# A change to a kernel

A Trainium2 kernel in raw Bass. Each change is traced through the code before it is run; then its result is given, and at the end why.

## The inputs

From the reference program:

~~~python
D_MODEL = 1024
BATCH = 1
SEQ = 256
DEPTH = 2
N_MIXERS = 2
N_A = (DEPTH + 1) // 2
N_B = DEPTH // 2
SSM_EXPAND = 2
D_INNER = SSM_EXPAND * D_MODEL
SSM_HEAD_DIM = 64
SSM_HEADS = D_INNER // SSM_HEAD_DIM
SSM_GROUPS = 8
SSM_HPG = SSM_HEADS // SSM_GROUPS
SSM_STATE = 128
CONV_K = 4
CONV_DIM = D_INNER + 2 * SSM_GROUPS * SSM_STATE
SSM_IN_DIM = D_INNER + CONV_DIM + SSM_HEADS
NORM_GROUP = D_INNER // SSM_GROUPS
CHUNK = 128
DT_MIN = 0.001
DT_MAX = 0.1
MLA_HEADS = 16
Q_LORA = 384
KV_LORA = 256
QK_NOPE = 64
QK_ROPE = 32
V_DIM = 64
QK_DIM = QK_NOPE + QK_ROPE
MLA_IN_DIM = Q_LORA + KV_LORA + QK_ROPE
ROPE_THETA = 10000.0
Q_BLOCK = 128
D_FF = 2816
EPS = 1e-6
DEPTH_2 = 1
CHUNK_2 = 64
MLSTM_HEADS = 4
MLSTM_HD = D_MODEL // MLSTM_HEADS
MLSTM_W = MLSTM_HEADS * MLSTM_HD
DIFF_HEADS = 8
DIFF_HD = D_MODEL // (2 * DIFF_HEADS)
DIFF_W = DIFF_HEADS * 2 * DIFF_HD
RET_HEADS = 4
RET_HD = D_MODEL // RET_HEADS
RET_W = RET_HEADS * RET_HD
N_IN = sum(IN_SIZES)
def setup_inputs(seed=0):
    out = dict(first_inputs(seed))
    for name, value in second_inputs(seed + 1).items():
        if name != "x":
            out[name + "_2"] = value
    return out
def setup_inputs(seed=0):
    import zlib
    import numpy as np
    out = dict(_drawn_inputs(seed))
    spreads = {}
    factors = {'mla_q_a_norm': 6.337,
     'mla_q_norm': 6.525,
     'mla_k_norm': 6.452,
     'diff_lambda_2': 5.429,
     'diff_subln_2': 2.903}
    for name, (base, spread) in spreads.items():
        noise = np.random.default_rng([zlib.crc32(name.encode()), seed]).standard_normal(out[name].shape)
        drawn = base * np.exp(spread * noise) if base else spread * noise
        out[name] = __import__('jax').numpy.asarray(drawn.astype(out[name].dtype))
    for name, factor in factors.items():
        out[name] = (out[name] * factor).astype(out[name].dtype)
    return out
~~~

## The kernel

This version passes the check below. Parts that the changes do not touch are left out, as marked.

~~~python
import math
from contextlib import ExitStack
import numpy as np
import concourse.bass as bass
from concourse import mybir
FP32 = mybir.dt.float32
FP32R = mybir.dt.float32r
I32 = mybir.dt.int32
ALU = mybir.AluOpType
ACT = mybir.ActivationFunctionType
AX = mybir.AxisListType
P = 128
SEQ = 256
NT = SEQ // P
DM = 1024
KD = DM // P
EPS = 1e-6
# ... lines 18 to 20 left out
SLOTS = 3
BLK = 2048
# ... lines 23 to 26 left out
CONV_K = 4
MH, QL, KVL, DN, DR, DV = 16, 384, 256, 64, 32, 64
DQ = DN + DR
HR = DR // 2
# ... lines 31 to 33 left out
LH, LD = 4, 256
LDV = LD + 1
DH, DHD = 8, 64
# ... lines 37 to 44 left out
LINE = 512
# ... lines 46 to 56 left out
class Chain:
    def __init__(self, eng, sem):
        self.eng, self.sem, self.n = eng, sem, 0
    def mark(self, ins):
        ins.then_inc(self.sem, 1)
        self.n += 1
    def wait(self):
        self.eng.wait_ge(self.sem, self.n)
    def link(self, ins):
        self.mark(ins)
        self.wait()
def build(nc, x, positions, norm_w, ffn_w_gate, ffn_w_up, ffn_w_down, ssm_w_in, ssm_conv_w,
# ... lines 69 to 73 left out
    with ctx:
# ... lines 75 to 119 left out
        N = {}
# ... lines 121 to 167 left out
        NB = len(blocks)
        raw = [sb(f"raw{s}", [P, BLK], align=LINE) for s in range(SLOTS)]
        whi = [sb(f"whi{s}", [P, BLK], FP32R, align=LINE) for s in range(SLOTS)]
        wlo = [sb(f"wlo{s}", [P, BLK], FP32R, align=LINE) for s in range(SLOTS)]
        raw_loaded = [sem(f"raw_loaded{s}") for s in range(SLOTS)]
        hi_done, lo_done, block_used = sem("hi_done"), sem("lo_done"), sem("block_used")
        xs_ = sb("x_sb", [P, NT, DM])
        xn = sb("xn", [P, NT, DM])
# ... lines 176 to 198 left out
        PS = ctx.enter_context(nc.psum_tensor("PS", [P, 8, 512], FP32))
        psD = PS[:, 0:4, :]
# ... lines 201 to 205 left out
        pe_own, act_own, dve_own, pool_own = (sem(f"{e}_own") for e in ("pe", "act", "dve", "pool"))
# ... lines 207 to 213 left out
        var = sb("var", [P, NT])
        rstd = sb("rstd", [P, NT])
# ... lines 216 to 220 left out
        F, S_N, S_X = sems("ffn", F_NAMES), sems("norm", N_NAMES), sems("scaled", S_NAMES)
        quarter_done, x_added = sem("quarter_done"), sem("x_added")
        BY_HALF = [(0, 0), (1, 0), (0, 1), (1, 1)]
        BY_TILE = [(0, 0), (0, 1), (1, 0), (1, 1)]
# ... lines 225 to 231 left out
        def load_block(sp, b, n, it=0):
            if n >= SLOTS or not isinstance(it, int):
                sp.wait_ge(lo_done, n + 1 - SLOTS + SLOTS * it)
            for place, src in b.loads:
                sp.dma_start(place(raw[n % SLOTS]), src).then_inc(raw_loaded[n % SLOTS], 16)
        def split_hi(act, n, it=0):
            s, size = n % SLOTS, blocks[n].size
            act.wait_ge(raw_loaded[s], 32 * (n // SLOTS + 1) + 32 * it)
            if n >= SLOTS or not isinstance(it, int):
                act.wait_ge(block_used, n + 1 - SLOTS + SLOTS * it)
            act.activation(whi[s][:, 0:size], raw[s][:, 0:size], ACT.Copy).then_inc(hi_done, 1)
        def split_lo(dve, n, it=0):
            s, size = n % SLOTS, blocks[n].size
            dve.wait_ge(hi_done, n + 1 + SLOTS * it)
            dve.tensor_tensor(wlo[s][:, 0:size], raw[s][:, 0:size], whi[s][:, 0:size].bitcast(FP32),
                              ALU.subtract).then_inc(lo_done, 1)
        def wait_block(pe, n, it=0):
            pe.wait_ge(lo_done, n + 1 + SLOTS * it)
        def wait_high(pe, n, it=0):
            pe.wait_ge(hi_done, n + 1 + SLOTS * it)
# ... lines 252 to 255 left out
        def by_high(pe, o, lh, ll, rh, start):
            pe.matmul(o, lh, rh, start=start, stop=False)
            pe.matmul(o, ll, rh, start=False, stop=False)
        def mul_rows(pe, n, it, k0, nk, width, banks, first, last, Xh=XTh, Xl=XTl, ready=None, part=None):
            s, part = n % SLOTS, part or range(nk)
            wait_high(pe, n, it)
            for k in part:
                if ready is not None:
                    pe.wait_ge(*ready(k0 + k))
                sl = slice(k * width, (k + 1) * width)
                for t in range(NT):
                    ts_ = slice(t * P, (t + 1) * P)
                    by_high(pe, banks[t], Xh[:, k0 + k, ts_], Xl[:, k0 + k, ts_], whi[s][:, sl], first and k == 0)
            wait_block(pe, n, it)
            for k in part:
                sl = slice(k * width, (k + 1) * width)
                for t in range(NT):
                    m = pe.matmul(banks[t], Xh[:, k0 + k, t * P:(t + 1) * P], wlo[s][:, sl], start=False,
                                  stop=last and k == nk - 1)
            if part[-1] == nk - 1:
                m.then_inc(block_used, 1)
            return m
        def mul_out_part(pe, n, lefts, t, k, first, last, bank=lambda t, c: psD[:, 2 * t + c, :], halves=(0, 1)):
            s, (lh, ll) = n % SLOTS, lefts[k]
            for c in halves:
# ... lines 281 to 286 stand in the diff
                for c in range(2):
                    for k in range(2):
                        for t in range(NT):
                            m = mul_out_part(pe, n, lefts, t, k, first, last, bank, (c,))
                    m.then_inc(*((by_half, 1) if c == 0 else (block_used, 1)))
                return m
            s = n % SLOTS
            wait_high(pe, n, it)
            for k in range(2):
                for t in range(NT):
                    for c in range(2):
                        sl = slice(k * DM + c * 512, k * DM + (c + 1) * 512)
                        by_high(pe, bank(t, c), lefts[k][0](t), lefts[k][1](t), whi[s][:, sl], first and k == 0)
            wait_block(pe, n, it)
            for k in range(2):
                for t in range(NT):
                    for c in range(2):
                        sl = slice(k * DM + c * 512, k * DM + (c + 1) * 512)
                        m = pe.matmul(bank(t, c), lefts[k][0](t), wlo[s][:, sl], start=False, stop=last and k == 1)
            m.then_inc(block_used, 1)
            return m
        def last_product(pe, n, lefts, order, norm=None):
            wait_block(pe, n)
            for q, (t, c) in enumerate(order):
# ... lines 311 to 314 left out
                m.then_inc(*((quarter_done, 1) if q < 3 else (block_used, 1)))
# ... lines 316 to 322 left out
        def mul_features(pe, n, bank, it=0):
# ... lines 324 to 332 left out
            m.then_inc(block_used, 1)
# ... lines 334 to 460 left out
        GATE, UP = PS[:, 6:8, :], PS[:, 4:6, :]
# ... lines 462 to 513 left out
        def ffn_dve(dve, i, at, norm):
# ... lines 515 to 524 left out
            def gated(j, ready, free=None, up=UP):
                if free is not None:
                    dve.wait_ge(F["al_done"], free)
                dve.wait_ge(block_used, ready)
                dve.tensor_reduce(out=ff_a[:, :, :], in_=halves_of(up), axis=AX.X, op=ALU.add)\
                   .then_inc(F["up_summed"], 1)
                dve.wait_ge(F["silu_done"], f0 + j + 1)
                dve.wait_ge(F["up_summed"], f0 + j + 1)
                dve.tensor_tensor(flat(ff_a), flat(ff_a), flat(ff_s), ALU.mult).then_inc(F["a_done"], 1)
# ... lines 534 to 557 left out
        def hi_upto(act, at, n):
            while at.n <= min(n, NB - 1):
                split_hi(act, at.n)
                at.n += 1
        def lo_upto(dve, at, n):
            while at.n <= min(n, NB - 1):
                split_lo(dve, at.n)
                at.n += 1
# ... lines 566 to 596 left out
        def norm_act(act, i, col, Xh=XTh):
            S = S_N
# ... lines 599 to 608 left out
        def start_act(act, at):
            S, half = S_N, BLK // 2
# ... lines 611 to 625 left out
        def start_dve(dve, at):
            half = BLK // 2
# ... lines 628 to 638 left out
        def variance(dve, i):
            dve.wait_ge(S_N["sq_done"], NT * (i + 1))
            dve.tensor_scalar(var[:, :], stat[:, :], 1.0 / DM, EPS, ALU.mult, ALU.add).then_inc(S_N["var_done"], 1)
        def rstd_tables(dve, i):
            dve.wait_ge(S_N["rstd_done"], i + 1)
            dve.tensor_scalar(rstd_half[:, :], rstd[:, :], 0.5, None, ALU.mult).then_inc(S_N["half_done"], 1)
# ... lines 645 to 648 left out
        def x_low(dve, i, col, c, Xh=XTh, Xl=XTl):
# ... lines 650 to 654 left out
        def norm_dve(dve, i, col, add, at=None, upto=None, Xh=XTh, Xl=XTl):
            for q in range(3):
                add(q)
            x_low(dve, i, col, 0, Xh, Xl)
            add(3)
            if upto is not None:
                lo_upto(dve, at, upto)
            variance(dve, i)
            if upto is not None:
                rstd_tables(dve, i)
            x_low(dve, i, col, 1, Xh, Xl)
            if upto is None:
                rstd_tables(dve, i)
# ... lines 668 to 684 left out
            for k in range(KD):
                act.wait_ge(S_X["scaled_done"], s0 + k + 1)
                act.activation(XTh[:, k, :], scaled_x(i, k), ACT.Copy).then_inc(S_X["h_done"], 1)
# ... lines 688 to 695 stand in the diff
                        k = 2 * b + c
# ... lines 697 to 721 stand in the diff
        ang = sb("ang", [P, NT, HR])
        turns = sb("turns", [P, NT, HR])
        trig = sb("trig", [P, 2, NT, HR])
# ... lines 725 to 773 left out
        A = sems("ssm", "in xb e dq dt dta dtN coln acc tap silu turned nat z b masked e_done m dx y y_read yz sq var r gs "
# ... lines 775 to 783 left out
        def ssm_pe(pe):
# ... lines 785 to 885 left out
            for g in range(SSM_G):
# ... lines 887 to 889 left out
                left = [(lambda t, k=k: gTh[:, k, t * P:(t + 1) * P], lambda t, k=k: gTl[:, k, t * P:(t + 1) * P])
# ... lines 891 to 895 left out
        def conv_act(act, S, i, n, tiles, taps, bias, prev):
            if n is not None:
# ... lines 898 to 900 left out
                for c in range(2):
                    m = act.activation(conv_acc[:, i % 2, c, :], features(i)[:, c, :], ACT.Identity,
                                       scale=taps(tiles[c], CONV_K - 1), bias=bias(tiles[c]))
# ... lines 904 to 921 left out
        def ssm_act(act, at):
# ... lines 923 to 956 left out
            def high(g):
                act.wait_ge(A["gt"], g + 1)
                for c in range(2):
                    k = 2 * g + c
                    act.activation(gTh[:, k, :], psG[:, g % 2, c * SEQ:(c + 1) * SEQ], ACT.Copy,
                                   scale=cols[0][:, 112 + k:113 + k]).then_inc(A["gh"], 1)
# ... lines 963 to 1150 left out
        def mla_tables_pool(pool, own):
# ... lines 1152 to 1159 left out
            pool.affine_select(out=notyet[:, 2 * P:TRI], in_=notyet[:, 2 * P:TRI], compare_op=ALU.is_ge, fill=-BIG,
                               base=0, pattern=[[-1, P]], channel_multiplier=1).then_inc(M["mask"], 1)
# ... lines 1162 to 1204 left out
        def mla_pe(pe):
# ... lines 1206 to 1215 left out
            def q_part(g, part):
                mul_rows(pe, N[f"q{g}"], 0, 0, 3, 4 * DQ, [Q_BANKS[g][:, t, 0:4 * DQ] for t in range(NT)], True, True,
                         Xh=cTh, Xl=cTl, ready=lambda k: (M["cl"], k + 1), part=part)
            def kv_part(g, part):
                mul_rows(pe, N[f"kv{g}"], 0, 3, 2, 4 * (DN + DV), [KV_BANKS[g][:, t, :] for t in range(NT)], True, True,
                         Xh=cTh, Xl=cTl, ready=lambda k: (M["cl"], k + 1), part=part)
            def turn_heads(kind, g, half, bank):
# ... lines 1223 to 1230 left out
                src = k_of(g) if kind == "k" else q_of(g)
# ... lines 1232 to 1344 left out
        def mla_act(act, at):
# ... lines 1346 to 1377 left out
            def turned(kind, g, half, bank):
# ... lines 1379 to 1381 left out
                act.activation(dst[:, h:h + 2, :], PS[0:DQ, bank, :].rearrange("p (h n) -> p h n", h=2), ACT.Copy,
                               scale=q_gain[:, 0:1] if kind == "q" else 1.0).then_inc(M["tc"], 1)
# ... lines 1384 to 1456 left out
        def mla_dve(dve, at, own):
# ... lines 1458 to 1460 left out
            dve.tensor_scalar(mvar[:, 0, :], mss[:, 0, :], 1.0 / QL, EPS, ALU.mult, ALU.add).then_inc(M["var"], 1)
# ... lines 1462 to 1500 left out
            dve.tensor_scalar(mvar[:, 2, :], mss[:, 2, :], 1.0 / DR, EPS, ALU.mult, ALU.add).then_inc(M["var"], 1)
# ... lines 1502 to 1539 left out
            def out_done(g):
                hs = slice(4 * g, 4 * g + 4)
# ... lines 1542 to 1546 left out
            for h in range(MH + 2):
                if h < MH:
# ... lines 1549 to 1551 left out
                    for t, sl in enumerate((slice(0, P), slice(P, TRI))):
                        m = dve.tensor_tensor_reduce(out=sS[:, h % 2, sl], in0=psG[:, 0, sl], in1=notyet[:, sl],
                                                     scale=1.0, scalar=-3.0e38, op0=ALU.add, op1=ALU.max,
                                                     accum_out=mx[:, h % 2, t:t + 1])
                    own.link(m)
                    dve.tensor_scalar(nmx[:, h % 2, :], mx[:, h % 2, :], -DQ ** -0.5, None, ALU.mult).then_inc(M["nm"], 1)
# ... lines 1558 to 1597 left out
        def mla_pool(pool, own):
            half = neghalf[:, 0:1]
# ... lines 1600 to 1651 left out
        Y = sb("Y", [P, NT, DM], where=b2)
        GT = sb("GT", [P, NT, DM], where=b2)
        HTh = sb("HTh", [P, KD, SEQ], FP32R, where=b2, align=LINE)
        HTl = sb("HTl", [P, KD, SEQ], FP32R, where=b2, align=LINE)
        gain_row = sb("gain_row", [P, DM], where=b2)
# ... lines 1657 to 1671 left out
        zss = sb("zss", [P, NT, 2], where=b2)
        zvar = sb("zvar", [P, NT, 2], where=b2)
# ... lines 1674 to 1677 left out
        with ExitStack() as sub:
# ... lines 1679 to 1681 left out
            AWT = sb("AWT", [P, TRI], where=sub)
            RV = sb("RV", [P, NT, DM], where=sub)
        b2.close()
        later = notyet
# ... lines 1686 to 1696 stand in the diff
                pe.wait_ge(*wait(pair))
            mul_rows(pe, n0 + k, 0, 4 * h, 4, 512, [psD[:, 2 * pair + t, :] for t in range(NT)], h == 0, h == 1)
        def scores_T(pe, h):
# ... lines 1700 to 1725 left out
        def b2_pe(pe):
# ... lines 1727 to 1731 left out
            for i in range(8):
                if i >= 3:
                    pe.wait_ge(B["tap"], max(i - 3, 1))
                if i == 3:
                    pe.wait_ge(B["cp"], 1)
                if i:
                    mul_features(pe, N["mqk"] + i, psD[:, FEATURE_BANK[i % 4], :])
                if i == 7:
                    pe.wait_ge(B["gr"], 1)
# ... lines 1741 to 1747 left out
            mul_rows(pe, N["mv_rest"], 0, 0, 4, 512, [psD[:, b, :] for b in (1, 2)], True, False)
            mul_rows(pe, N["mv_rest"] + 1, 0, 4, 4, 512, [psD[:, b, :] for b in (1, 2)], False, True)
            pe.wait_ge(B["silu"], 8)
            pe.wait_ge(B["gcol"], 1)
            for h in range(LH):
# ... lines 1753 to 1757 left out
                half_chunk(pe, N["mo"], h, lambda q: (B["cp"], 2))
                pe.wait_ge(B["W"], h + 1)
                pe.wait_ge(B["cp"], 2)
                pe.wait_ge(B["vone"], 1)
# ... lines 1762 to 1773 stand in the diff
                if i >= 4:
                    pe.wait_ge(B["fcp"], i - 3)
                mul_pairs(pe, N["dqk"] + i, pair_banks(i))
            def diff_scores(h):
                if h:
                    pe.wait_ge(B["dm"], h)
                for c in range(2):
                    ps = slice(c * DHD, (c + 1) * DHD)
# ... lines 1782 to 1787 stand in the diff
                if c == 0:
                    pe.wait_ge(B["fcp"], 8)
                    diff_scores(0)
            for h in range(DH + 2):
# ... lines 1792 to 1797 stand in the diff
                    pe.wait_ge(B["atc"], g + 1)
                    if g:
                        pe.wait_ge(B["h"], LH + g)
# ... lines 1801 to 1803 left out
                    pe.matmul(psS[:, P:2 * P], AWT[:, 2 * P:TRI], v[:, 1, :], start=False, stop=True).then_inc(B["o"], 1)
                if 1 <= h <= DH:
                    pe.wait_ge(B["aw"], h)
# ... lines 1807 to 1816 stand in the diff
                if i >= 4:
                    pe.wait_ge(B["fcp"], 8 + i - 3)
                mul_pairs(pe, N["rqk"] + i, pair_banks(i))
            for h in range(LH):
# ... lines 1821 to 1823 left out
                scores_T(pe, h).then_inc(B["s"], 1)
                half_chunk(pe, N["rg"], h, lambda q: (B["fcp"], 15 + q))
                pe.wait_ge(B["W"], LH + h + 1)
# ... lines 1827 to 1840 stand in the diff
        def values_act(act, at, n, dst):
            for c in range(2):
                hi_upto(act, at, n + 2 * c + 3)
                act.wait_ge(block_used, n + 2 * c + 2)
                act.activation(dst(c), PS[:, 2 * c:2 * c + 2, :] if dst(c).shape[-1] == 512 else
                               PS[:, 2 * c:2 * c + 2, :].rearrange("p t (h n) -> p t h n", h=2), ACT.Copy)\
                   .then_inc(B["cp"], 1)
        def gate_act(act, at, n, c, func, free):
            hi_upto(act, at, n + 2 * c + 3)
            act.wait_ge(block_used, n + 2 * c + 2)
            if free is not None:
                act.wait_ge(*free)
            act.activation(GT[:, :, c * 512:(c + 1) * 512], PS[:, 2 * c:2 * c + 2, :], func).then_inc(B["gev"], 1)
# ... lines 1854 to 1868 left out
        def features_dve(dve, at, n):
            for i in range(8):
                lo_upto(dve, at, n + i + 2)
                dve.wait_ge(block_used, n + i + 1)
                dve.tensor_reduce(out=QK[:, 2 * i:2 * i + 2, :], in_=pair_banks(i).rearrange("p c (h n) -> p c n h", h=2),
                                  axis=AX.X, op=ALU.add).then_inc(B["fcp"], 1)
        def retention_values(act, c):
            act.wait_ge(block_used, N["rv"] + 4 * c + 2)
            act.activation(RV[:, :, c * 512:(c + 1) * 512], PS[:, 2:4, :], ACT.Copy).then_inc(B["cp"], 1)
        def b2_act(act, at):
# ... lines 1879 to 1883 left out
            act.wait_ge(block_used, N["mv"] + 2)
            for t in range(NT):
                m = act.activation(Vh[:, t, 0:2, 0:LD], psG[:, t, :].rearrange("p (h n) -> p h n", h=2), ACT.Copy,
                                   scale=rstd[:, t:t + 1])
            m.then_inc(B["cp"], 1)
            hi_upto(act, at, N["if"] + 2)
            n = N["mqk"]
            for i in range(9):
                hi_upto(act, at, n + i + 2)
                if i == 1:
                    act.wait_ge(B["x0"], 1)
                    act.activation(grow[:, G_E, :], grow[:, G_Q, :], ACT.Exp, scale=-1.0).then_inc(B["e"], 1)
# ... lines 1896 to 1898 left out
                if i == 6:
                    act.wait_ge(B["gr"], 1)
                    act.activation(grow[:, G_LN, :], grow[:, G_Q, :], ACT.Exp, scale=-1.0).then_inc(B["e"], 1)
                    act.wait_ge(B["lam"], 1)
                    act.activation(lsum[:, :], lsum[:, :], ACT.Exp).then_inc(B["lam"], 1)
                conv_act(act, B, i, (n + i if i else N["mqk0"]) if i < 8 else None, (2 * i, 2 * i + 1), b2_taps,
                         lambda ct: 0.0, QK[:, 2 * (i - 1):2 * i, :] if i else None)
            hi_upto(act, at, N["mv_rest"] + 3)
            act.wait_ge(block_used, N["mv_rest"] + 2)
            act.activation(Vh[:, :, 2:4, 0:LD], PS[:, 1:3, :].rearrange("p t (h n) -> p t h n", h=2), ACT.Copy)\
               .then_inc(B["cp"], 1)
            for h in range(LH):
                hi_upto(act, at, N["mo"] + h + 2)
                act.wait_ge(B["seg"], h + 1)
                act.activation(gate_w[:, :], gate_w[:, :], ACT.Exp, scale=-1.0).then_inc(B["w"], 1)
# ... lines 1914 to 1922 stand in the diff
            for h in range(DH + 1):
                hi_upto(act, at, filled(h))
                if h < DH:
                    act.wait_ge(B["nm"], h + 1)
                    for t, sl in enumerate((slice(0, P), slice(P, TRI))):
                        for c in range(2):
                            act.activation(U[:, h % 2, c, sl], U[:, h % 2, c, sl], ACT.Exp, scale=DHD ** -0.5,
                                           bias=dnm[:, h % 2, t, c:c + 1],
                                           accum_out=dsum[:, h % 2, t, c:c + 1]).then_inc(B["de"], 1)
                if h in (2, 8):
                    c = h // 8
                    act.wait_ge(block_used, N["gd"] + 4 * c + 2)
                    act.wait_ge(B["yv"], 1)
                    act.activation(GT[:, :, c * 512:(c + 1) * 512], PS[:, 0:2, :], ACT.Sigmoid).then_inc(B["gev"], 1)
                if h == 5:
                    retention_values(act, 0)
                if h >= 1:
                    g = h - 1
                    act.wait_ge(B["at"], g + 1)
                    if g:
                        act.wait_ge(B["o"], LH + g)
# ... lines 1944 to 1952 stand in the diff
                act.activation(rdec[:, h, :], gate_w[:, :], ACT.Exp,
                               scale=math.log(1.0 - 2.0 ** (-5.0 - h))).then_inc(B["rtab"], 1)
            features_act(act, at, N["rqk"])
            for h in range(LH):
                hi_upto(act, at, N["rg"] + h + 2)
# ... lines 1958 to 1968 stand in the diff
            for q, (t, c) in enumerate(BY_TILE):
                act.wait_ge(*((quarter_done, 3 * (i - 1) + q + 1) if q < 3 else (block_used, used)))
# ... lines 1971 to 1991 stand in the diff
                sl = slice(h * 512, (h + 1) * 512)
                dve.scalar_tensor_tensor(out=xs_[:, t, sl], in0=xn[:, t, sl], scalar=post_rstd[:, t:t + 1],
                                         in1=xs_[:, t, sl], op0=ALU.mult, op1=ALU.add).then_inc(x_added, 1)
            return add
        def post_pool(pool, i):
            for t in range(NT):
                pool.wait_ge(B["zvar"], NT * i + t + 1)
                pool.tensor_tensor(post_rstd[:, t:t + 1], var[:, t:t + 1], neghalf[:, 0:1], ALU.pow).then_inc(B["zr"], 1)
        def head_variance_dve(dve, i, width):
            dve.wait_ge(B["sq"], NT * (i + 1))
            dve.tensor_scalar(ovar[:, i, :], oss[:, i, :], 1.0 / width, EPS, ALU.mult, ALU.add).then_inc(B["var"], 1)
        def head_norm_dve(dve, own, i, width, eps_scale=None):
            if eps_scale is None:
                head_variance_dve(dve, i, width)
            else:
# ... lines 2007 to 2009 left out
                dve.tensor_scalar(ovar[:, i, :], ovar[:, i, :], 1.0 / width, EPS, ALU.mult, ALU.add).then_inc(B["var"], 1)
            dve.wait_ge(B["r"], i + 1)
        def gate_out_dve(dve, first):
            for c in range(2):
                dve.wait_ge(B["gev"], first + c)
                dve.tensor_tensor(xn[:, :, c * 512:(c + 1) * 512], xn[:, :, c * 512:(c + 1) * 512],
                                  GT[:, :, c * 512:(c + 1) * 512], ALU.mult).then_inc(B["hs"], 1)
        def b2_dve(dve, at, own):
# ... lines 2018 to 2023 left out
            def lambda_input():
# ... lines 2025 to 2028 left out
                dve.tensor_reduce(out=lsum[:, :], in_=ff_a[:, 0, 0:2 * DHD].rearrange("p (k n) -> p k n", k=2), axis=AX.X,
                                  op=ALU.add).then_inc(B["lam"], 1)
                own.link(dve.tensor_scalar(sub_row[:, :], sub_row[:, :], 1.0 - LAM_INIT, None, ALU.mult))
            def gate_input():
                dve.wait_ge(block_used, N["if"] + 1)
# ... lines 2034 to 2051 left out
            def gate_sums():
# ... lines 2053 to 2057 left out
                dve.tensor_tensor(grow[:, G_Q, :], grow[:, G_B, :], grow[:, G_CM, :], ALU.add).then_inc(B["gr"], 1)
# ... lines 2059 to 2075 left out
            for h in range(LH + 1):
# ... lines 2077 to 2086 left out
                if h:
# ... lines 2088 to 2096 left out
                    for t in range(NT):
                        m = dve.tensor_scalar(xn[:, t, g * LD:(g + 1) * LD], PS[:, 6 + t, 0:LD], den[:, 2, t:t + 1], None,
                                              ALU.mult)
                    m.then_inc(B["h"], 1)
                if h < LH:
                    dve.wait_ge(B["w"], h + 1)
                    if h:
                        dve.wait_ge(B["o"], h)
                    dve.scalar_tensor_tensor(out=W[:, :], in0=psG[:, 0, 0:TRI], scalar=LD ** -0.5, in1=gate_w[:, :],
                                             op0=ALU.mult, op1=ALU.mult).then_inc(B["W"], 1)
# ... lines 2107 to 2113 stand in the diff
            dve.wait_ge(B["gev"], 4)
            dve.tensor_tensor(Y[:, :, :].rearrange("p t n -> p (t n)"), flatD, GT[:, :, :].rearrange("p t n -> p (t n)"),
                              ALU.mult).then_inc(B["yv"], 1)
            dve.wait_ge(B["dtab"], 2)
# ... lines 2118 to 2121 left out
            dve.wait_ge(B["lam"], 2)
# ... lines 2123 to 2125 left out
            lo_upto(dve, at, N["dv"] + 5)
            for h in range(DH + 3):
                if h < DH:
                    slope = 2.0 ** (-8.0 * (h + 1.0) / DH)
                    dve.wait_ge(B["ssq"], h + 1)
                    if h >= 2:
                        dve.wait_ge(B["aw"], h - 1)
# ... lines 2133 to 2136 left out
                    dve.tensor_reduce(out=dmx[:, h % 2, 0, :], in_=U[:, h % 2, :, 0:P], axis=AX.X, op=ALU.max)\
                       .then_inc(B["dm"], 1)
                    own.link(dve.tensor_reduce(out=dmx[:, h % 2, 1, :], in_=U[:, h % 2, :, P:TRI], axis=AX.X, op=ALU.max))
                    dve.wait_ge(B["dm"], h + 1)
                    dve.tensor_scalar(dnm[:, h % 2, :, :], dmx[:, h % 2, :, :], -DHD ** -0.5, None, ALU.mult)\
                       .then_inc(B["nm"], 1)
                if h >= 3:
                    head_variance_dve(dve, LH + h - 3, P)
                if 1 <= h <= DH:
                    g, u = h - 1, (h - 1) % 2
                    dve.wait_ge(B["de"], 4 * g + 4)
                    own.mark(dve.reciprocal(dinv[:, g % 4, :], dsum[:, u, :, 0]))
# ... lines 2149 to 2153 left out
                    for t, sl in enumerate((slice(0, P), slice(P, TRI))):
                        m = dve.scalar_tensor_tensor(out=AW[:, sl], in0=U[:, u, 1, sl], scalar=dmix[:, t:t + 1],
                                                     in1=U[:, u, 0, sl], op0=ALU.mult, op1=ALU.add)
                    m.then_inc(B["aw"], 1)
                if h >= 3:
                    g = h - 3
                    dve.wait_ge(B["r"], LH + g + 1)
                    own.link(dve.tensor_tensor(ors[:, LH + g, :], ors[:, LH + g, :], dinv[:, g % 4, :], ALU.mult))
                    for t in range(NT):
                        m = dve.scalar_tensor_tensor(out=xn[:, t, g * P:(g + 1) * P], in0=psS[:, t * P:(t + 1) * P],
                                                     scalar=ors[:, LH + g, t:t + 1], in1=sub_row[:, :],
# ... lines 2165 to 2171 stand in the diff
            lo_upto(dve, at, N["rg"] + 1)
            dve.wait_ge(B["rtab"], LH + 1)
            own.link(dve.scalar_tensor_tensor(out=rdec[:, :, :], in0=rdec[:, :, :], scalar=LD ** -0.5,
                                              in1=causal[:, :].unsqueeze(1).to_broadcast([P, LH, TRI]),
                                              op0=ALU.mult, op1=ALU.mult))
            for h in range(LH + 1):
                if h < LH:
                    dve.wait_ge(B["s"], LH + h + 1)
                    if h:
                        dve.wait_ge(B["o"], LH + DH + h)
                    dve.tensor_tensor(W[:, :], psG[:, 0, 0:TRI], rdec[:, h, :], ALU.mult).then_inc(B["W"], 1)
                if h:
                    g = h - 1
                    head_norm_dve(dve, own, LH + DH + g, LD)
                    for t in range(NT):
                        m = dve.tensor_scalar(xn[:, t, g * LD:(g + 1) * LD], PS[:, 6 + t, 0:LD],
                                              ors[:, LH + DH + g, t:t + 1], None, ALU.mult)
                    m.then_inc(B["h"], 1)
# ... lines 2190 to 2207 stand in the diff
            dve.wait_ge(B["gev"], gev)
            own.link(dve.tensor_tensor(GT[:, :, :].rearrange("p t n -> p (t n)"), flatD,
                                       GT[:, :, :].rearrange("p t n -> p (t n)"), ALU.mult))
            dve.tensor_tensor(Y[:, :, :], Y[:, :, :], GT[:, :, :], ALU.add).then_inc(B["yv"], 1)
        def b2_pool(pool, own):
            for h in range(LH):
                pool.wait_ge(B["var"], h + 1)
                pool.tensor_tensor(ors[:, h, :], ovar[:, h, :], neghalf[:, 0:NT], ALU.pow).then_inc(B["r"], 1)
            pool.wait_ge(B["o"], LH)
            pool.iota(dist[:, 0:P], [[-1, P]], base=0, channel_multiplier=1, allow_small_or_imprecise_dtypes=True)\
                .then_inc(B["dtab"], 1)
            pool.iota(dist[:, P:TRI], [[-1, SEQ]], base=P, channel_multiplier=1, allow_small_or_imprecise_dtypes=True)\
                .then_inc(B["dtab"], 1)
            for g in range(DH):
                i = LH + g
                pool.wait_ge(B["var"], i + 1)
                pool.tensor_tensor(ors[:, i, :], ovar[:, i, :], neghalf[:, 0:NT], ALU.pow).then_inc(B["r"], 1)
            pool.wait_ge(B["h"], LH + DH)
# ... lines 2226 to 2229 left out
            pool.tensor_scalar(gate_w[:, :], gate_w[:, :], 0.0, None, ALU.max).then_inc(B["rtab"], 1)
            for h in range(LH):
                i = LH + DH + h
                pool.wait_ge(B["var"], i + 1)
# ... lines 2234 to 2237 left out
        def _(sp):
# ... lines 2239 to 2253 left out
            def first_block(k, nk, done):
                v = ffn_w_gate[0, 0].rearrange("(c p) n -> p c n", p=P)
                sp.dma_start(raw[0][:, k * FCH:(k + nk) * FCH].rearrange("p (k n) -> p k n", n=FCH),
                             v[:, k:k + nk, 0:FCH]).then_inc(done, 16)
# ... lines 2258 to 2263 left out
            for src, r, at in NROW[1:]:
                sp.dma_start(rows[r][at:at + src.shape[0], :], src).then_inc(s_rows, 16)
# ... lines 2266 to 2303 left out
        def _(pool):
# ... lines 2305 to 2310 left out
            pool.affine_select(out=ident[:, :], in_=ident[:, :], compare_op=ALU.not_equal, fill=1.0,
                               base=0, pattern=[[-1, P]], channel_multiplier=1).then_inc(s_const, 1)
# ... lines 2313 to 2354 left out
        def _(dve):
# ... lines 2356 to 2368 left out
            norm_dve(dve, 1, 8, add_ffn(dve, 1, 0), at, N["z"] + 1, X1h, X1l)
            ssm_dve(dve, at, own)
            norm_dve(dve, 2, 16, adds(dve, 2, BY_HALF, N["ssm_out"] + 8, lambda t: 1.0))
            ffn_dve(dve, 1, at, 2)
            norm_dve(dve, 3, 24, add_ffn(dve, 3, 1))
            ffn_dve(dve, 2, at, 3)
            norm_dve(dve, 4, 32, add_ffn(dve, 4, 2), at, N["cq"] + 1)
            mla_dve(dve, at, own)
            norm_dve(dve, 5, 40, adds(dve, 5, BY_HALF, N["mla_out"] + 4, lambda t: 1.0))
            ffn_dve(dve, 3, at, 5)
            norm_dve(dve, 6, 48, add_ffn(dve, 6, 3), at, N["mv"] + 1, HTh, HTl)
            b2_dve(dve, at, own)
            norm_dve(dve, 7, 64, post_dve(dve, own, 0, (B["in"], 80)))
            ffn_dve(dve, 4, at, 7)
            post = post_dve(dve, own, 1, (B["in"], 96), lambda t: rstd[:, t:t + 1])
            for q in range(4):
                post(q)
        @block.tensor
        def _(pe):
            own = Chain(pe, pe_own)
            pe.wait_ge(s_const, 4)
# ... lines 2390 to 2418 left out
~~~

## The check

Each version is built for the chip and then run in the instruction-level simulator with its race detector on. The run must end, and the outputs must be finite and agree with the reference within bounds. A version can fail by a data race, a semaphore race, a deadlock, NaN or inf, wrong values, a read of memory that it has not written, or a refusal by the build. The simulator fills memory that was never written with NaN and refuses most reads of bytes that still belong to an earlier tile. The race detector takes semaphore waits and drains, with what follows from them, as order. Queue order serves between TensorE's matmuls and transposes, except in the row-tile case below; on another engine it does not order a compute instruction's write after an earlier compute instruction's read, whatever the distance. It also counts as data races, when nothing orders them, two engines on one PSUM bank and 32-partition quadrant, reads included; two matmuls from different row tiles of one tiling mode into one bank and quadrant; and two Pool instructions in which different Q7 cores both read or both write the same 16 partitions, the cores being counted from each operand's start partition. A wait on an engine's compute instruction covers its earlier compute instructions. Most reads of SBUF or PSUM bytes last written under another tensor's name are refused, padding included.

## Change 1, to the kernel above

~~~diff
--- before.py
+++ after.py
@@ -281,6 +281,22 @@
                 sl = slice(k * DM + c * 512, k * DM + (c + 1) * 512)
                 m = mm3(pe, bank(t, c), lh(t), ll(t), whi[s][:, sl], wlo[s][:, sl], first and k == 0, last and k == 1)
             return m
+        def mul_out_held(pe, n, lefts, cells, hold):
+            s = n % SLOTS
+            wait_high(pe, n)
+            for part in (cells[0:2], cells[2:4]):
+                if part == cells[2:4]:
+                    pe.wait_ge(*hold)
+                for k in range(2):
+                    for t, c in part:
+                        sl = slice(k * DM + c * 512, k * DM + (c + 1) * 512)
+                        by_high(pe, psD[:, 2 * t + c, :], lefts[k][0](t), lefts[k][1](t), whi[s][:, sl], k == 0)
+            wait_block(pe, n)
+            for k in range(2):
+                for t, c in cells:
+                    sl = slice(k * DM + c * 512, k * DM + (c + 1) * 512)
+                    m = pe.matmul(psD[:, 2 * t + c, :], lefts[k][0](t), wlo[s][:, sl], start=False, stop=False)
+            m.then_inc(block_used, 1)
         def mul_out(pe, n, it, lefts, first, last, bank=lambda t, c: psD[:, 2 * t + c, :], by_half=None):
             if by_half:
                 wait_block(pe, n, it)
@@ -688,8 +704,8 @@
         def norm_pool(pool, i):
             pool.wait_ge(S_N["var_done"], i + 1)
             pool.tensor_tensor(rstd[:, :], var[:, :], neghalf[:, 0:NT], ALU.pow).then_inc(S_N["rstd_done"], 1)
-        def left_pe(pe, S, src, ready):
-            for b in range(4):
+        def left_pe(pe, S, src, ready, blocks_of=range(4)):
+            for b in blocks_of:
                 pe.wait_ge(*ready(b))
                 for c in range(2):
                     for t in range(NT):
@@ -697,25 +713,29 @@
                         m = pe.transpose(flatG[:, (2 * k + t) * P:(2 * k + t + 1) * P], src[:, t, k * P:(k + 1) * P],
                                          ident[:, :])
                 m.then_inc(S["lt"], 1)
-        def left_act(act, S, Xh, base=0):
-            for b in range(4):
+        def left_act(act, S, Xh, base=0, blocks_of=range(4)):
+            for b in blocks_of:
                 act.wait_ge(S["lt"], base + b + 1)
                 act.activation(Xh[:, 2 * b:2 * b + 2, :], PS[:, 4 + b, :].rearrange("p (k n) -> p k n", k=2), ACT.Copy)\
                    .then_inc(S["lh"], 1)
-        def left_dve(dve, S, Xh, Xl, base=0):
-            for b in range(4):
+        def left_dve(dve, S, Xh, Xl, base=0, blocks_of=range(4)):
+            for b in blocks_of:
                 dve.wait_ge(S["lh"], base + b + 1)
                 dve.tensor_tensor(Xl[:, 2 * b:2 * b + 2, :], PS[:, 4 + b, :].rearrange("p (k n) -> p k n", k=2),
                                   Xh[:, 2 * b:2 * b + 2, :].bitcast(FP32), ALU.subtract).then_inc(S["ll"], 1)
-        def project_pe(pe, S, n, Xh, Xl, base=0, by_tile=None, by_half=None):
+        def project_pe(pe, S, n, Xh, Xl, base, cells, hold, turn_rest=None, by_tile=None, by_half=None):
             for b in range(4):
                 pe.wait_ge(S["ll"], base + b + 1)
                 left = [(lambda t, k=k: Xh[:, k, t * P:(t + 1) * P], lambda t, k=k: Xl[:, k, t * P:(t + 1) * P])
                         for k in (2 * b, 2 * b + 1)]
-                if by_tile and b == 3:
+                if b == 0:
+                    mul_out_held(pe, n, left, cells, hold)
+                    if turn_rest is not None:
+                        turn_rest()
+                elif by_tile and b == 3:
                     last_product(pe, n + b, left, by_tile)
                 else:
-                    mul_out(pe, n + b, 0, left, b == 0, b == 3, by_half=by_half if b == 3 else None)
+                    mul_out(pe, n + b, 0, left, False, b == 3, by_half=by_half if b == 3 else None)
         posi = sb("posi", [P, NT], I32)
         posf = sb("posf", [P, NT])
         freq = sb("freq", [P, HR])
@@ -1686,11 +1706,19 @@
         grow = Y[0:LH, :, :].rearrange("p t (r n) -> p (t r) n", n=SEQ)
         G_F, G_E, G_LN, G_D, G_Q, G_I, G_B, G_CM = range(8)
         B = sems("b2", "in x0 e gr gcolt gcol acc tap silu cp gev vone hs yv fcp s seg w W o sq var r h "
-                       "lt lh ll dm nm de aw at atc ssq lam dtab rtab zsq zvar zr half")
+                       "lt lh ll dm nm de aw at atc ssq lam dtab rtab zsq zvar zr half y1")
         def chunk(pe, n, pair):
             banks = [psD[:, 2 * pair + t, :] for t in range(NT)]
             mul_rows(pe, n, 0, 0, 4, 512, banks, True, False)
             mul_rows(pe, n + 1, 0, 4, 4, 512, banks, False, True)
+        def gate_chunks(pe, n, gev, turns):
+            for k in range(4):
+                if k % 2 == 0:
+                    pe.wait_ge(B["gev"], gev + k // 2)
+                if k == 3:
+                    turns()
+                mul_rows(pe, n + k, 0, 4 * (k % 2), 4, 512, [psD[:, 2 * (k // 2) + t, :] for t in range(NT)],
+                         k % 2 == 0, k % 2 == 1)
         def half_chunk(pe, n0, k, wait):
             pair, h = k // 2, k % 2
             if h == 0:
@@ -1762,12 +1790,8 @@
                 if h:
                     pe.wait_ge(B["h"], h)
                 values_T(pe, h, LDV).then_inc(B["o"], 1)
-            for c in range(2):
-                pe.wait_ge(B["gev"], 1 + c)
-                chunk(pe, N["gm"] + 2 * c, c)
-            left_pe(pe, B, xn, lambda b: (B["hs"], b // 2 + 1))
-            pe.wait_ge(B["gev"], 4)
-            project_pe(pe, B, N["mlstm_out"], HTh, HTl)
+            gate_chunks(pe, N["gm"], 1, lambda: left_pe(pe, B, xn, lambda b: (B["hs"], b // 2 + 1)))
+            project_pe(pe, B, N["mlstm_out"], HTh, HTl, 0, BY_TILE, (B["gev"], 4))
             for i in range(8):
                 if i == 2:
                     pe.wait_ge(B["yv"], 1)
@@ -1782,6 +1806,8 @@
                     pe.matmul(psG[:, c, 0:P], QK[ps, h, 0:P], QK[ps, KD + h, 0:P], start=True, stop=True)
                     m = pe.matmul(psG[:, c, P:TRI], QK[ps, h, P:SEQ], QK[ps, KD + h, :], start=True, stop=True)
                 m.then_inc(B["ssq"], 1)
+            def turn_heads_of(of):
+                left_pe(pe, B, xn, lambda b: (B["h"], LH + 2 * b + 2), of)
             for c in range(2):
                 pe.wait_ge(B["fcp"], 7 + c)
                 chunk(pe, N["dv"] + 2 * c, c)
@@ -1792,6 +1818,9 @@
                 if h < DH:
                     if h:
                         diff_scores(h)
+                if h == DH + 1:
+                    pe.wait_ge(B["dm"], DH)
+                    turn_heads_of(range(2))
                 fill_steps(pe, h)
                 if h >= 2:
                     g = h - 2
@@ -1807,10 +1836,9 @@
                     for c in range(3):
                         m = pe.transpose(psT[:, c * P:(c + 1) * P], AW[:, c * P:(c + 1) * P], ident[:, :])
                     m.then_inc(B["at"], 1)
-            left_pe(pe, B, xn, lambda b: (B["h"], LH + 2 * b + 2))
+            turn_heads_of(range(2, 3))
             pe.wait_ge(B["gev"], 6)
-            pe.wait_ge(B["cp"], 6)
-            project_pe(pe, B, N["diff_out"], HTh, HTl, 4)
+            project_pe(pe, B, N["diff_out"], HTh, HTl, 4, BY_TILE, (B["cp"], 6), lambda: turn_heads_of(range(3, 4)))
             for i in range(8):
                 if i == 2:
                     pe.wait_ge(B["yv"], 2)
@@ -1827,14 +1855,12 @@
                 if h:
                     pe.wait_ge(B["h"], LH + DH + h)
                 values_T(pe, h, LD, RV).then_inc(B["o"], 1)
-            for c in range(2):
-                pe.wait_ge(B["gev"], 7 + c)
-                chunk(pe, N["gr"] + 2 * c, c)
-            left_pe(pe, B, xn, lambda b: (B["hs"], 2 + b // 2 + 1))
-            pe.wait_ge(B["gev"], 10)
-            project_pe(pe, B, N["ret_out"], HTh, HTl, 8, by_half=B["half"])
-            left_pe(pe, B, Y, lambda b: (B["yv"], 3 + b // 2))
-            project_pe(pe, B, N["y_out"], HTh, HTl, 12, by_tile=BY_TILE)
+            gate_chunks(pe, N["gr"], 7, lambda: left_pe(pe, B, xn, lambda b: (B["hs"], 2 + b // 2 + 1)))
+            project_pe(pe, B, N["ret_out"], HTh, HTl, 8, BY_TILE, (B["gev"], 10), by_half=B["half"])
+            def turn_y(of):
+                left_pe(pe, B, Y, lambda b: (B["yv"], 3 + b), of)
+            turn_y(range(2))
+            project_pe(pe, B, N["y_out"], HTh, HTl, 12, BY_HALF, (B["y1"], 1), lambda: turn_y(range(2, 4)), by_tile=BY_TILE)
             turn_x(pe, 7, 0)
         def b2_taps(ct, j):
             return cols[2][:, j * 2 * KD + ct:j * 2 * KD + ct + 1]
@@ -1914,9 +1940,10 @@
                 squares_act(act, h, LD, [PS[:, 6, 0:LD], PS[:, 7, 0:LD]])
                 if h % 2:
                     gate_act(act, at, N["mo"], h // 2, ACT.Sigmoid, None)
-            for c in range(2):
-                gate_act(act, at, N["gm"], c, ACT.Sigmoid, (B["hs"], c + 1))
+            gate_act(act, at, N["gm"], 0, ACT.Sigmoid, (B["hs"], 1))
+            hi_upto(act, at, N["mlstm_out"])
             left_act(act, B, HTh)
+            gate_act(act, at, N["gm"], 1, ACT.Sigmoid, (B["hs"], 2))
             hi_upto(act, at, N["mlstm_out"] + 4)
             features_act(act, at, N["dqk"])
             values_act(act, at, N["dv"], lambda c: V[:, :, c * 512:(c + 1) * 512])
@@ -1944,9 +1971,13 @@
                     act.activation(AWT[:, :], psT[:, 0:TRI], ACT.Copy).then_inc(B["atc"], 1)
                 if h >= 2:
                     diff_squares(act, h - 2)
+            left_act(act, B, HTh, 4, range(2))
+            hi_upto(act, at, N["diff_out"] + 1)
+            retention_values(act, 1)
             diff_squares(act, DH - 1)
-            retention_values(act, 1)
-            left_act(act, B, HTh, 4)
+            left_act(act, B, HTh, 4, range(2, 3))
+            hi_upto(act, at, N["diff_out"] + 2)
+            left_act(act, B, HTh, 4, range(3, 4))
             hi_upto(act, at, N["diff_out"] + 4)
             for h in range(LH):
                 act.wait_ge(B["rtab"], 1)
@@ -1958,11 +1989,14 @@
                 squares_act(act, LH + DH + h, LD, [PS[:, 6, 0:LD], PS[:, 7, 0:LD]])
                 if h % 2:
                     gate_act(act, at, N["rg"], h // 2, ACT.Silu, (B["yv"], 2))
-            for c in range(2):
-                gate_act(act, at, N["gr"], c, ACT.Sigmoid, (B["hs"], 2 + c + 1))
+            gate_act(act, at, N["gr"], 0, ACT.Sigmoid, (B["hs"], 3))
+            hi_upto(act, at, N["ret_out"])
             left_act(act, B, HTh, 8)
+            gate_act(act, at, N["gr"], 1, ACT.Sigmoid, (B["hs"], 4))
             hi_upto(act, at, N["ret_out"] + 4)
-            left_act(act, B, HTh, 12)
+            left_act(act, B, HTh, 12, range(2))
+            hi_upto(act, at, N["y_out"] + 2)
+            left_act(act, B, HTh, 12, range(2, 4))
             hi_upto(act, at, N["y_out"] + 5)
             post_act(act, 7, N["y_out"] + 4)
         def post_act(act, i, used, scale=lambda t: 1.0):
@@ -1971,21 +2005,28 @@
                 act.activation(Y[:, t, c * 512:(c + 1) * 512], psD[:, 2 * t + c, :], ACT.Square, scale=scale(t),
                                accum_out=zss[:, t, c:c + 1]).then_inc(B["zsq"], 1)
         def post_dve(dve, own, i, gain_ready, scale=None):
+            def gained(q):
+                t, c = BY_TILE[q]
+                dve.wait_ge(B["zsq"], 4 * i + q + 1)
+                return dve.tensor_tensor(xn[:, t, c * 512:(c + 1) * 512], psD[:, 2 * t + c, :],
+                                         gain_row[:, c * 512:(c + 1) * 512], ALU.mult)
+            def variance_of(t):
+                dve.wait_ge(B["zsq"], 4 * i + 2 * t + 2)
+                own.link(dve.tensor_scalar(zvar[:, t, :], zss[:, t, :], 1.0 / DM, EPS / 2, ALU.mult, ALU.add))
+                dve.tensor_tensor(var[:, t:t + 1], zvar[:, t, 0:1], zvar[:, t, 1:2], ALU.add).then_inc(B["zvar"], 1)
             def add(q):
                 t, h = BY_TILE[q]
+                if q == 0:
+                    dve.wait_ge(*gain_ready)
+                    own.mark(gained(0))
+                    variance_of(0)
+                    own.link(gained(1))
+                if q == 1:
+                    own.mark(gained(2))
+                    variance_of(1)
+                if q == 3:
+                    own.link(gained(3))
                 if h == 0:
-                    dve.wait_ge(*gain_ready)
-                    for c in range(2):
-                        dve.wait_ge(B["zsq"], 4 * i + 2 * t + c + 1)
-                        own.mark(dve.tensor_scalar(zvar[:, t, c:c + 1], zss[:, t, c:c + 1], 1.0 / DM, EPS / 2,
-                                                   ALU.mult, ALU.add))
-                        if c:
-                            own.wait()
-                            dve.tensor_tensor(var[:, t:t + 1], zvar[:, t, 0:1], zvar[:, t, 1:2], ALU.add)\
-                               .then_inc(B["zvar"], 1)
-                        m = dve.tensor_tensor(xn[:, t, c * 512:(c + 1) * 512], psD[:, 2 * t + c, :],
-                                              gain_row[:, c * 512:(c + 1) * 512], ALU.mult)
-                    own.link(m)
                     dve.wait_ge(B["zr"], NT * i + t + 1)
                     if scale is not None:
                         own.link(dve.tensor_tensor(post_rstd[:, t:t + 1], post_rstd[:, t:t + 1], scale(t), ALU.mult))
@@ -2107,7 +2148,7 @@
                     lo_upto(dve, at, N["mo"] + h + 2)
             dve.wait_ge(B["h"], LH)
             gate_out_dve(dve, 1)
-            lo_upto(dve, at, N["mlstm_out"] + 1)
+            lo_upto(dve, at, N["mlstm_out"])
             left_dve(dve, B, HTh, HTl)
             lo_upto(dve, at, N["mlstm_out"] + 4)
             dve.wait_ge(block_used, N["mlstm_out"] + 4)
@@ -2165,7 +2206,12 @@
                                                      op0=ALU.mult, op1=ALU.mult)
                     m.then_inc(B["h"], 1)
                 lo_upto(dve, at, filled(h))
-            left_dve(dve, B, HTh, HTl, 4)
+                if h == DH + 1:
+                    left_dve(dve, B, HTh, HTl, 4, range(2))
+                    lo_upto(dve, at, N["diff_out"] + 1)
+            left_dve(dve, B, HTh, HTl, 4, range(2, 3))
+            lo_upto(dve, at, N["diff_out"] + 2)
+            left_dve(dve, B, HTh, HTl, 4, range(3, 4))
             lo_upto(dve, at, N["diff_out"] + 4)
             add_gated(dve, own, N["diff_out"] + 4, 6)
             features_dve(dve, at, N["rqk"])
@@ -2190,18 +2236,31 @@
                 lo_upto(dve, at, N["rg"] + h + 2)
             dve.wait_ge(B["h"], 2 * LH + DH)
             gate_out_dve(dve, 7)
-            lo_upto(dve, at, N["ret_out"] + 1)
+            lo_upto(dve, at, N["ret_out"])
             left_dve(dve, B, HTh, HTl, 8)
             lo_upto(dve, at, N["ret_out"] + 4)
             dve.wait_ge(B["gev"], 10)
-            for c, done in enumerate(((B["half"], 1), (block_used, N["ret_out"] + 4))):
-                dve.wait_ge(*done)
-                sl = slice(c * 512, (c + 1) * 512)
+            def gated(c, lo, hi):
+                sl = slice(c * 512 + lo, c * 512 + hi)
                 for t in range(NT):
-                    m = dve.tensor_tensor(GT[:, t, sl], psD[:, 2 * t + c, :], GT[:, t, sl], ALU.mult)
-                own.link(m)
+                    m = dve.tensor_tensor(GT[:, t, sl], psD[:, 2 * t + c, lo:hi], GT[:, t, sl], ALU.mult)
+                return m
+            def y_sum(b):
+                sl = slice(b * 256, (b + 1) * 256)
                 dve.tensor_tensor(Y[:, :, sl], Y[:, :, sl], GT[:, :, sl], ALU.add).then_inc(B["yv"], 1)
-            left_dve(dve, B, HTh, HTl, 12)
+            dve.wait_ge(B["half"], 1)
+            for b in range(2):
+                own.link(gated(0, b * 256, (b + 1) * 256))
+                y_sum(b)
+            left_dve(dve, B, HTh, HTl, 12, range(1))
+            dve.wait_ge(block_used, N["ret_out"] + 4)
+            gated(1, 0, 512).then_inc(B["y1"], 1)
+            dve.wait_ge(B["y1"], 1)
+            y_sum(2)
+            y_sum(3)
+            left_dve(dve, B, HTh, HTl, 12, range(1, 2))
+            lo_upto(dve, at, N["y_out"] + 2)
+            left_dve(dve, B, HTh, HTl, 12, range(2, 4))
             lo_upto(dve, at, N["y_out"] + 4)
         def add_gated(dve, own, used, gev):
             dve.wait_ge(block_used, used)
~~~

### Trace

1. Hunks in order.
- `mul_out_held`: new; block n into `psD` banks 2t+c, `hold` wait before `cells[2:4]`.
- `left_pe/act/dve`: gain `blocks_of`; block b uses bank 4+b, counts `lt`, `lh`, `ll`.
- `project_pe`: b==0 goes through `mul_out_held`, then `turn_rest`.
- New semaphore `y1`; `gate_chunks` puts the transposes before k==3.
- mLSTM, diff, retention and y sections of PE: transposes split or moved earlier; `gev` 4, `cp` 6, `gev` 10, `y1` become holds.
- ACT: `left_act` before the second `gate_act`; diff tail reordered.
- `post_dve`: restructured.
- DVE: `lo_upto` bounds lowered; `left_dve` split; `yv` now rises four times (3..6).

2. `mul_out_held` flags. Each bank gets `start` at k==0 of `by_high`, one group per bank; the later blocks pass `first=False`. With BY_TILE, `cells[0:2]` are banks 0,1 and `cells[2:4]` banks 2,3; with BY_HALF they are 0,2 then 1,3. The sums are the same as in `mul_out`.

3. mLSTM gate, g=N["gm"], `mlstm_out` taken as g+4 from the `hi_upto` bounds. `split_hi(n)` needs `block_used>=n-2`. ACT: `gate_act(gm,0)` runs hi up to g+3 (needs g+1), waits g+2, gives `gev` 3. `hi_upto(g+4)` needs g+2, met. `left_act` waits on `lt`. PE issues the turns after k=2, needing `hs` 1,2 and hi/lo of g+2. DVE's h=LH-1 trip ran `lo_upto(mo+5)`, which is g+1 if mo+4=g. Then `gate_out_dve` gives `hs` 1,2 from `gev` 1,2, then `lo_upto(g+4)` needs only hi g+2..g+4, all issued before `left_act`. No cycle. `gate_act(gm,1)` then runs hi up to g+5, needing `block_used>=g+3`, and waits g+4, both reachable.

4. Does PE start banks 0,1 before ACT has read them? `project_pe` waits `ll>=1`, after `lh>=1`, which ACT issues after the `gev` 3 activation; a wait covers earlier instructions. Banks 2,3 are held by `gev` 4. `gev` 4 needs lo of g+3 only. DVE's `left_dve` finishes and `lo_upto(g+8)` follows. Banks 4..7 for the turns: `hs` comes after `dve.wait_ge(B["h"], LH)`, as before. The retention gate (`gev` 7..10, `hs` 3,4) has the same shape and closes on the same lines.

5. Diff section, PE at h=9: waits `dm>=8`, turns blocks 0,1 into banks 4,5, waiting `h>=6` and `h>=8`. DVE marks `h` for g=h-3, so value 4+g+1; 8 comes at g=3, DVE trip 6. `dm` 8 comes from trip 7's `tensor_reduce`, after that trip's reads of `psG` (body left out), so banks 4,5 are free. These waits do not depend on PE trip 9.

6. Is the tail circular? PE trip 9 does `fill_steps(9)`, then g=7 waits `atc>=8` and `h>=11` (g=6, DVE trip 9). DVE trip 9 needs `sq` of g=6, done by ACT in its trip 8 (`diff_squares(6)`), before `left_act`. DVE then does `lo_upto(filled(9))` and `left_dve(range(2))`, needing `lh` 5,6, from ACT directly after its loop, needing `lt` 5,6 from step 5. ACT's last loop call was `hi_upto(filled(8))`, and `hi_upto(diff_out+1)` now comes after `left_act`, while DVE's `lo_upto(filled(9))` stands before `left_dve`. If `filled(9)>filled(8)`, DVE waits for hi that ACT issues after `left_act`; `left_act` needs only PE's turns, so it arrives. `filled` and `fill_steps` are left out.

7. ACT `hi_upto(diff_out+1)` needs `block_used>=diff_out-1`, and `retention_values(1)` needs `rv+6`. From the indices `gd+4c+2` and `rv+4c+2`, the blocks interleave as gd,gd+1,rv,rv+1,gd+4,gd+5,rv+4,rv+5, giving diff_out=rv+6. Both counts come from fill steps, which end by PE trip 9 at the latest; their lo comes from `lo_upto(filled(h))`, in DVE trip 9 at the latest. `diff_squares(7)` needs `o` of g=7, from PE trip 9. DVE `lo_upto(diff_out+1)` needs hi only. Then trip 10 needs `sq` of g=7 and gives `h`=12. PE's block 2 turn waits `h>=10`, block 3 `h>=12`, the latter after `mul_out_held`, which needs `ll` 5, `cp` 6 and lo(diff_out): all earlier. `hi_upto(diff_out+2)` needs `block_used>=diff_out`, already met. No cycle appears in the printed lines.

8. Do the turns into banks 6,7 collide with `psS`/`psT`? The definitions are left out. With `psG` at banks 4,5 (`W` reads `psG[:,0]`, `flatG` spans 4..7), `psS` and `psT` fall in 6,7 in an order not printed. `turn_heads_of(range(2,3))` writes bank 6 after `h>=10` only. The old `left_pe` wrote bank 6 under the same wait `LH+2*2+2`, directly after the loop, and that version passes, so the last readers of bank 6 are covered there. If `psT` is bank 6: ACT's last read is `atc` 8, which PE waits on in trip 9. Bank 7 with `psS` is written after `h>=12`, the last DVE read, which follows `sq`. Those waits are untouched.

9. `HTh`/`HTl` columns 0..3 are now written earlier, while fill steps may still be running. Do they read `HTh`? `chunk` and `half_chunk` call `mul_rows` with the defaults `XTh`, `XTl`. In the gate case, `mul_rows` k=3 runs beside `left_act` writing `HTh`, and also reads `XTh`. Earlier PE readers of `HTh` precede the transposes whose `lt` gates the write. Aliasing of the allocations is left out.

10. y section. `half>=1` means c=0 banks 0,2 are complete. DVE gates columns 0:256, `own.link`, `y_sum(0)` gives `yv` 3; 256:512 gives 4. PE writes banks 1,3 meanwhile, different banks. `turn_y` block b reads columns 256b..256b+255 after `yv>=3+b`, matching. Bank 4 overwrite: PE already waited `ll` 9..12 in the ret projection. `mul_out_held` starts banks 0,2 after `ll>=13`, issued after both gated reads. Banks 1,3 wait on `y1`, on the last `gated(1,...)` instruction. DVE waits `y1` before `y_sum(2)` reads `GT`. lo(y_out): `lo_upto(ret_out+4)` needs hi(ret+4), needing `block_used>=ret+2`, met. `lo_upto(y_out+2)` needs `block_used>=y_out`, met; ACT's hi comes after `lh` 14. `lt` 15,16 follow `mul_out_held`, after `yv` 5,6. `post_act` writes `Y` after `quarter_done`, behind all transposes.

11. `post_dve`. q=0: `gained(0)` waits `zsq` 4i+1, so ACT has left bank 0; ACT moves to bank 1. `variance_of(0)` waits 4i+2, `own.link` covers the mark. `gained(1)` linked, so `xn[0]` is ready. q=1: `gained(2)` marked, then covered by the link in `variance_of(1)`, waiting 4i+4. q=2 waits `zr` 2. q=3 links `gained(3)` before its use. For i=0 `zsq` 4 is now needed before the second `x_added` of this norm; `post_act` issues all four squares without waiting on DVE, and PE's `last_product` precedes `turn_x`. `var` writes keep their earlier position relative to `zsq` waits. Writes to `xn[1]` follow `zsq`, behind all PE reads. Values are unchanged.

12. No printed line shows an unordered access, count mismatch or cycle. The riskiest new access is PE's early transpose into banks 4,5 at h=9, closed by `pe.wait_ge(B["dm"], DH)`, with `filled`/`fill_steps` and the buffer aliasing unseen. The version is expected to pass.

Verdict before the run: it passes the check (chance of passing: 72 in 100).

### Result

The version passed the check. It also gave the right result on a Trainium2 chip.

## Why change 1 passed

A near version failed with a data race:

~~~text
PsumBankConflict: PSUM bank conflict (core 0): Activation READ(PS) and the earlier DVE READ(PS) both use PSUM bank 0, partitions 0-31, and nothing orders them: the earlier instruction is DVE instruction #1270 and engine Activation is only synchronized with DVE instructions through #1268.
Prior Instruction I-4651 : DVE TensorTensor wait:S[quarter_done]>=19 out=[dt.float32@xn_set:[[2048, 128], [1, 512]]] in=[dt.float32@PS_set:[[4096, 128], [1, 512]], dt.float32@gain_row_set:[[1024, 128], [1, 512]]] op=AluOpType.mult  update:S[dve_own]++1
[cut]
~~~

From that version to this one:

~~~diff
--- before.py
+++ after.py
@@ -2005,8 +2005,8 @@
                 act.activation(Y[:, t, c * 512:(c + 1) * 512], psD[:, 2 * t + c, :], ACT.Square, scale=scale(t),
                                accum_out=zss[:, t, c:c + 1]).then_inc(B["zsq"], 1)
-        def post_dve(dve, own, i, gain_ready, used, scale=None):
+        def post_dve(dve, own, i, gain_ready, scale=None):
             def gained(q):
                 t, c = BY_TILE[q]
-                dve.wait_ge(*((quarter_done, 3 * (i + 6) + q + 1) if q < 3 else (block_used, used)))
+                dve.wait_ge(B["zsq"], 4 * i + q + 1)
                 return dve.tensor_tensor(xn[:, t, c * 512:(c + 1) * 512], psD[:, 2 * t + c, :],
                                          gain_row[:, c * 512:(c + 1) * 512], ALU.mult)
@@ -2021,8 +2021,9 @@
                     own.mark(gained(0))
                     variance_of(0)
-                    own.mark(gained(1))
-                    own.link(gained(2))
-                if q == 2:
+                    own.link(gained(1))
+                if q == 1:
+                    own.mark(gained(2))
                     variance_of(1)
+                if q == 3:
                     own.link(gained(3))
                 if h == 0:
@@ -2437,7 +2438,7 @@
             norm_dve(dve, 6, 48, add_ffn(dve, 6, 3), at, N["mv"] + 1, HTh, HTl)
             b2_dve(dve, at, own)
-            norm_dve(dve, 7, 64, post_dve(dve, own, 0, (B["in"], 80), N["y_out"] + 4))
+            norm_dve(dve, 7, 64, post_dve(dve, own, 0, (B["in"], 80)))
             ffn_dve(dve, 4, at, 7)
-            post = post_dve(dve, own, 1, (B["in"], 96), NB, lambda t: rstd[:, t:t + 1])
+            post = post_dve(dve, own, 1, (B["in"], 96), lambda t: rstd[:, t:t + 1])
             for q in range(4):
                 post(q)
~~~

The place most open to breakage is `gained(q)` in the rebuilt `post_dve`. It reads `psD[:, 2 * t + c, :]`, the bank that `post_act` reads for its `ACT.Square`. The deciding rule is in the check and in the Trainium skill, "PSUM — Partial Sum Buffer": two engines on one bank and quadrant collide even when both only read. The message agrees.

The line that keeps it right is `dve.wait_ge(B["zsq"], 4 * i + q + 1)`. `zsq` rises on the Square itself, and in BY_TILE q = 2t + c. DVE therefore enters a bank only after ACT has left it. The kernel before the change had the same protection as `4 * i + 2 * t + c + 1`.

The near version waited on `quarter_done`, `3 * (i + 6) + q + 1`, which is 19 for i = 0, q = 0. That is the `quarter_done>=19` of I-4651, which writes `xn` from `PS` and `gain_row` and raises `dve_own`: `own.mark(gained(0))`. `post_act(act, 7, ...)` waits for `3 * (7 - 1) + 0 + 1` = 19 as well. One PE increment released both readers onto bank 0. The message does not print the Activation instruction; it is likely that Square. The near version on a chip: not run.

The trace in hindsight. Step 11 decided it: `gained(0)` waits on `zsq` 4i+1, so ACT has left bank 0. Step 12 ranked the early transposes into banks 4, 5 as riskiest; the near version failed in `gained`, where it waited on `quarter_done` in place of `zsq`. Steps 5, 6, 8 and 9 rested on left-out lines (the `psG` reads, `filled`, `fill_steps`, `psS`, `psT`, the allocations). Steps 3, 7 and 10 inferred block numbers, such as diff_out = rv+6. Step 8 leaned partly on the old version passing. The pass settles those doubts for the check: no cycle in the diff tail, no conflict on banks 4 to 7, no aliasing fault on `HTh`.

To carry over. When a VectorE read of a PSUM bank is regrouped and ScalarE reads the same bank, check that one reader waits on the other's own increment for that bank, or that other waits or drains order the two reads. Both waiting on the same matmul count leaves the two reads unordered.
